# The raw weight-part differences t1 and t3 of the MLP's down products move from the Pool engine to the Vector engine

A Trainium2 kernel in raw Bass, reviewed for correctness before it was run.

## The reference

~~~python
import math
import jax
import jax.numpy as jnp
from jax import lax
import numpy as np
D_MODEL = 1024
BATCH = 1
SEQ = 512
DEPTH = 1
HG_HEADS = 4
HG_DK = 128
HG_DV = 128
HG_K = HG_HEADS * HG_DK
HG_V = HG_HEADS * HG_DV
HG_CHUNK = 64
NSA_HEADS = 8
NSA_KV = 2
NSA_DH = 64
NSA_HPG = NSA_HEADS // NSA_KV
NSA_Q = NSA_HEADS * NSA_DH
NSA_KVW = NSA_KV * NSA_DH
CMP_BLOCK = 32
CMP_STRIDE = 16
CMP_HID = 128
SEL_BLOCK = 64
SEL_TOPK = 8
WINDOW = 512
Q_BLOCK = 128
FORCE_BONUS = 1000.0
REL_BUCKETS = 32
REL_MAX_DIST = 1024
D_FF = 4 * D_MODEL
EPS = 1e-6
NEG_BIG = -1e30
_SPLITS = (HG_K, HG_K, HG_V, HG_V, NSA_Q, NSA_KVW, NSA_KVW, NSA_KVW, NSA_KVW, NSA_KVW, NSA_KVW, 3 * NSA_HEADS, D_MODEL, D_MODEL)
IN_COLS = sum(_SPLITS)
kernel_name = "hybrid_hgrn2_nsa_block"
def rms_norm(x, gain):
    xf = x.astype(jnp.float32)
    xf = xf * lax.rsqrt(jnp.mean(xf * xf, axis=-1, keepdims=True) + EPS)
    return xf.astype(x.dtype) * gain
def rel_bucket(dist):
    max_exact = REL_BUCKETS // 2
    d = jnp.maximum(dist, 0)
    df = jnp.maximum(d, 1).astype(jnp.float32)
    large = max_exact + (jnp.log(df / max_exact) / math.log(REL_MAX_DIST / max_exact) * (REL_BUCKETS - max_exact)).astype(jnp.int32)
    return jnp.where(d < max_exact, d, jnp.minimum(large, REL_BUCKETS - 1))
def masked_softmax(s, valid, axis):
    s = jnp.where(valid, s.astype(jnp.float32), NEG_BIG)
    p = jax.nn.softmax(s, axis=axis)
    return jnp.where(valid, p, 0.0)
def hgrn2_mixer(q, f_logit, i_in, g, lb, out_gain):
    dt = q.dtype
    B, S, _ = q.shape
    nc = S // HG_CHUNK
    z = f_logit.astype(jnp.float32)
    lbf = lb.astype(jnp.float32)
    log_f = jnp.logaddexp(jnp.log(lbf), jnp.log1p(-lbf) + jax.nn.log_sigmoid(z))
    k = (1.0 - lbf) * jax.nn.sigmoid(-z)
    def chunks(t, d):
        return t.astype(jnp.float32).reshape(B, nc, HG_CHUNK, HG_HEADS, d).transpose(1, 0, 3, 2, 4)
    xs = (chunks(q, HG_DK), chunks(k, HG_DK), chunks(log_f, HG_DK), chunks(i_in, HG_DV))
    causal = jnp.tril(jnp.ones((HG_CHUNK, HG_CHUNK), dtype=bool))[:, :, None]
    def step(state, inp):
        qb, kb, gb, vb = inp
        b = jnp.cumsum(gb, axis=2)
        diff = b[:, :, :, None, :] - b[:, :, None, :, :]
        decay = jnp.exp(jnp.where(causal, diff, -jnp.inf))
        scores = jnp.einsum('bhtd,bhsd,bhtsd->bhts', qb, kb, decay)
        o = jnp.einsum('bhtd,bhdv->bhtv', qb * jnp.exp(b), state) + jnp.einsum('bhts,bhsv->bhtv', scores, vb)
        b_last = b[:, :, -1:, :]
        new_state = jnp.exp(b_last[:, :, 0, :, None]) * state + jnp.einsum('bhsd,bhsv->bhdv', kb * jnp.exp(b_last - b), vb)
        return new_state, o
    state0 = jnp.zeros((B, HG_HEADS, HG_DK, HG_DV), jnp.float32)
    _, o = lax.scan(step, state0, xs)
    o = o.transpose(1, 0, 3, 2, 4).reshape(B, S, HG_HEADS, HG_DV)
    o = rms_norm(o, out_gain.astype(jnp.float32)) * jax.nn.silu(g.astype(jnp.float32).reshape(B, S, HG_HEADS, HG_DV))
    return o.reshape(B, S, HG_V).astype(dt)
def nsa_mixer(q, k_c, v_c, k_s, v_s, k_w, v_w, gate_logit, qk_gain, cmp_pos, cmp_w1, cmp_b1, cmp_w2, rel_bias):
    dt = q.dtype
    B, S, _ = q.shape
    G, HPG, DH = NSA_KV, NSA_HPG, NSA_DH
    scale = DH ** -0.5
    q = rms_norm(q.reshape(B, S, G, HPG, DH), qk_gain[0]).transpose(0, 2, 3, 1, 4)
    gates = jax.nn.sigmoid(gate_logit.astype(jnp.float32)).reshape(B, S, G, HPG, 3).transpose(0, 2, 3, 1, 4)
    def heads(t):
        return t.reshape(B, S, G, DH).transpose(0, 2, 1, 3)
    k_s = rms_norm(heads(k_s), qk_gain[2])
    v_s = heads(v_s)
    k_w = rms_norm(heads(k_w), qk_gain[3])
    v_w = heads(v_w)
    n_cmp = (S - CMP_BLOCK) // CMP_STRIDE + 1
    cmp_tok = np.arange(n_cmp)[:, None] * CMP_STRIDE + np.arange(CMP_BLOCK)[None, :]
    def compress(t, j):
        blk = heads(t)[:, :, cmp_tok] + cmp_pos[j]
        blk = blk.reshape(B, G, n_cmp, CMP_BLOCK * DH)
        return jax.nn.gelu(blk @ cmp_w1[j] + cmp_b1[j]) @ cmp_w2[j]
    k_cmp = rms_norm(compress(k_c, 0), qk_gain[1])
    v_cmp = compress(v_c, 1)
    cmp_end = jnp.asarray(cmp_tok[:, -1], jnp.int32)
    n_sel = S // SEL_BLOCK
    sel_start = np.arange(n_sel) * SEL_BLOCK
    overlap = jnp.asarray(((cmp_tok[:, 0][:, None] < sel_start[None, :] + SEL_BLOCK) & (cmp_tok[:, -1][:, None] >= sel_start[None, :])).astype(np.float32))
    sel_start_j = jnp.asarray(sel_start, jnp.int32)
    k_blk = k_s.reshape(B, G, n_sel, SEL_BLOCK, DH)
    v_blk = v_s.reshape(B, G, n_sel, SEL_BLOCK, DH)
    n_top = min(SEL_TOPK, n_sel)
    bi = jnp.arange(B)[:, None, None, None]
    gi = jnp.arange(G)[None, :, None, None]
    g6 = jnp.arange(G)[None, :, None, None, None, None]
    h6 = jnp.arange(HPG)[None, None, :, None, None, None]
    jj = jnp.arange(n_sel, dtype=jnp.int32)
    k_wp = jnp.pad(k_w, ((0, 0), (0, 0), (WINDOW, 0), (0, 0)))
    v_wp = jnp.pad(v_w, ((0, 0), (0, 0), (WINDOW, 0), (0, 0)))
    bias_gh = rel_bias.reshape(REL_BUCKETS, G, HPG).transpose(1, 2, 0)
    def block(qi):
        start = qi * Q_BLOCK
        qb = lax.dynamic_slice_in_dim(q, start, Q_BLOCK, axis=3)
        gb = lax.dynamic_slice_in_dim(gates, start, Q_BLOCK, axis=3)
        t = start + jnp.arange(Q_BLOCK, dtype=jnp.int32)
        dist_c = t[:, None] - cmp_end[None, :]
        s_c = jnp.einsum('bghqd,bgcd->bghqc', qb, k_cmp) * scale + bias_gh[:, :, rel_bucket(dist_c)]
        p_c = masked_softmax(s_c, dist_c >= 0, -1)
        o_c = jnp.einsum('bghqc,bgcd->bghqd', p_c, v_cmp)
        imp = jnp.einsum('bghqc,cj->bgqj', p_c, overlap)
        j_cur = t // SEL_BLOCK
        forced = (jj[None, :] == 0) | (jj[None, :] == j_cur[:, None]) | (jj[None, :] == j_cur[:, None] - 1)
        imp = jnp.where(sel_start_j[None, :] <= t[:, None], imp + FORCE_BONUS * forced, -1.0)
        _, idx = lax.top_k(imp, n_top)
        k_g = k_blk[bi, gi, idx]
        v_g = v_blk[bi, gi, idx]
        pos = idx[..., None] * SEL_BLOCK + jnp.arange(SEL_BLOCK, dtype=jnp.int32)
        dist_s = t[None, None, :, None, None] - pos
        bias_s = bias_gh[g6, h6, rel_bucket(dist_s)[:, :, None]]
        s_s = jnp.einsum('bghqd,bgqnkd->bghqnk', qb, k_g) * scale + bias_s
        p_s = masked_softmax(s_s, (dist_s >= 0)[:, :, None], (-2, -1))
        o_s = jnp.einsum('bghqnk,bgqnkd->bghqd', p_s, v_g)
        kw = lax.dynamic_slice_in_dim(k_wp, start, WINDOW + Q_BLOCK, axis=2)
        vw = lax.dynamic_slice_in_dim(v_wp, start, WINDOW + Q_BLOCK, axis=2)
        key_pos = start - WINDOW + jnp.arange(WINDOW + Q_BLOCK, dtype=jnp.int32)
        dist_w = t[:, None] - key_pos[None, :]
        valid_w = (dist_w >= 0) & (dist_w < WINDOW) & (key_pos[None, :] >= 0)
        s_w = jnp.einsum('bghqd,bgkd->bghqk', qb, kw) * scale + bias_gh[:, :, rel_bucket(dist_w)]
        p_w = masked_softmax(s_w, valid_w, -1)
        o_w = jnp.einsum('bghqk,bgkd->bghqd', p_w, vw)
        return gb[..., 0:1] * o_c + gb[..., 1:2] * o_s + gb[..., 2:3] * o_w
    out = lax.map(block, jnp.arange(S // Q_BLOCK))
    return out.transpose(1, 0, 4, 2, 3, 5).reshape(B, S, NSA_Q).astype(dt)
def setup_inputs(seed: int = 0) -> dict:
    key = jax.random.key(seed)
    ks = jax.random.split(key, 17)
    f32 = jnp.float32
    def nrm(k, shape, scale):
        return jax.random.normal(k, shape, f32) * scale
    def gain(k, shape):
        return 1.0 + 0.02 * jax.random.normal(k, shape, f32)
    return {
        "x": nrm(ks[0], (BATCH, SEQ, D_MODEL), 1.0),
        "rel_bias": nrm(ks[1], (REL_BUCKETS, NSA_HEADS), 0.5),
        "hg_lb_logits": nrm(ks[2], (DEPTH, HG_K), 0.5),
        "norm_mix": gain(ks[3], (DEPTH, D_MODEL)),
        "w_in": nrm(ks[4], (DEPTH, D_MODEL, IN_COLS), D_MODEL ** -0.5),
        "hg_out_gain": gain(ks[5], (DEPTH, HG_DV)),
        "nsa_qk_gain": gain(ks[6], (DEPTH, 4, NSA_DH)),
        "cmp_pos": nrm(ks[7], (DEPTH, 2, CMP_BLOCK, NSA_DH), 0.02),
        "cmp_w1": nrm(ks[8], (DEPTH, 2, CMP_BLOCK * NSA_DH, CMP_HID), (CMP_BLOCK * NSA_DH) ** -0.5),
        "cmp_b1": nrm(ks[9], (DEPTH, 2, CMP_HID), 0.01),
        "cmp_w2": nrm(ks[10], (DEPTH, 2, CMP_HID, NSA_DH), CMP_HID ** -0.5),
        "w_branch_a": nrm(ks[11], (DEPTH, HG_V, D_MODEL), HG_V ** -0.5),
        "w_branch_b": nrm(ks[12], (DEPTH, NSA_Q, D_MODEL), NSA_Q ** -0.5),
        "w_out": nrm(ks[13], (DEPTH, D_MODEL, D_MODEL), D_MODEL ** -0.5),
        "norm_mlp": gain(ks[14], (DEPTH, D_MODEL)),
        "w_up": nrm(ks[15], (DEPTH, D_MODEL, D_FF), D_MODEL ** -0.5),
        "w_down": nrm(ks[16], (DEPTH, D_FF, D_MODEL), 0.5 * D_FF ** -0.5),
    }
def reference(x, rel_bias, hg_lb_logits, norm_mix, w_in, hg_out_gain, nsa_qk_gain, cmp_pos, cmp_w1, cmp_b1, cmp_w2, w_branch_a, w_branch_b, w_out, norm_mlp, w_up, w_down):
    lb_cum = jnp.cumsum(jax.nn.softmax(hg_lb_logits.astype(jnp.float32), axis=0), axis=0)
    lower_bounds = lb_cum - lb_cum[0:1]
    offsets = np.cumsum(_SPLITS)[:-1].tolist()
    for l in range(DEPTH):
        h = rms_norm(x, norm_mix[l])
        (hq, hf, hi, hg, nq, kc, vc, ksl, vsl, kwn, vwn, ngate, gate_a, gate_b) = jnp.split(h @ w_in[l], offsets, axis=-1)
        y_a = hgrn2_mixer(hq, hf, hi, hg, lower_bounds[l], hg_out_gain[l]) @ w_branch_a[l]
        y_b = nsa_mixer(nq, kc, vc, ksl, vsl, kwn, vwn, ngate, nsa_qk_gain[l], cmp_pos[l], cmp_w1[l], cmp_b1[l], cmp_w2[l], rel_bias) @ w_branch_b[l]
        mixed = jax.nn.sigmoid(gate_a) * y_a + jax.nn.sigmoid(gate_b) * y_b
        x = x + mixed @ w_out[l]
        h = rms_norm(x, norm_mlp[l])
        x = x + jnp.square(jax.nn.relu(h @ w_up[l])) @ w_down[l]
    return x
_drawn_inputs = setup_inputs
def setup_inputs(seed=0):
    import zlib
    import numpy as np
    out = dict(_drawn_inputs(seed))
    spreads = {}
    factors = {'norm_mix': 3.583,
     'hg_out_gain': 7.643,
     'nsa_qk_gain': 8.0,
     'cmp_pos': 35.0,
     'cmp_b1': 57.837,
     'norm_mlp': 15.783,
     'rel_bias': 5.58}
    for name, (base, spread) in spreads.items():
        noise = np.random.default_rng([zlib.crc32(name.encode()), seed]).standard_normal(out[name].shape)
        drawn = base * np.exp(spread * noise) if base else spread * noise
        out[name] = jnp.asarray(drawn.astype(out[name].dtype))
    for name, factor in factors.items():
        out[name] = (out[name] * factor).astype(out[name].dtype)
    return out
~~~

## The kernel before

This version passed the check below.

Parts that the change does not touch are left out, as marked.

~~~python
from contextlib import ExitStack
import numpy as np
import concourse.bass as bass
from concourse import mybir
F32 = mybir.dt.float32
F32R = mybir.dt.float32r
U8 = mybir.dt.uint8
ACT = mybir.ActivationFunctionType
ALU = mybir.AluOpType
AX_X = mybir.AxisListType.X
P = 128
D = 1024
S = 512
KT = D // P
ST = S // P
HG = 4
NH = 8
DH = 64
NCMP = 31
FF = 4096
EPS = 1e-6
BIG = 1e30
CW = 1024
NRAW = 4
NSPLIT = 2
LEVELS = [1, 2, 4, 8, 16, 32, 64, 128, 256]
SC_LEVEL = [12, 16, 20, 24, 28, 30, 32]
SC_128 = 32
TW = 640
CHUNKS = [f"{a}{h}" for h in range(HG) for a in "fq"] + [f"i{c}" for c in range(4)]
# ... lines 31 to 34 left out
N_STRAIGHT = len(CHUNKS)
QUARTERS = 4
UP_T = FF // P // QUARTERS
PAIRS = UP_T // 2
N_CHUNKS = N_STRAIGHT + QUARTERS * 2 * UP_T
AT = {name: n for n, name in enumerate(CHUNKS)}
FIRST = N_STRAIGHT % 4 + 4
FORMS = ["u11", "u12", "u22", "s1", "s3", "s2", "s4"]
PRODUCTS = [("s1", "t1", "c"), ("u11", "b11", "a"), ("s3", "t3", "b"), ("s4", "b22", "c"), ("s2", "t2", "b"),
            ("u12", "b21", "a"), ("u22", "t4", "b")]
SPLITS = [part for _, part, _ in PRODUCTS]
PLAIN = [part for part in SPLITS if part[0] == "b"]
SUMS = [part for part in SPLITS if part[0] == "t"]
RAW_PARTS = ["b12", "b11", "b22", "b21"]
STEPS = UP_T + 2 * len(SPLITS)
POOL_HI = 4
SMALL = 55
N_CONSTS = 5
NT = 32
LAG = 3
VALUES = LAG + 2
GB_AFTER = {3: "gb2", 8: "gb3", 12: "gb4", 20: "gb5", 28: "gb6", 33: "gb7"}
GATE_AT = {7: "gb2", 11: "gb3", 15: "gb4", 23: "gb5", 31: "gb6"}
GB7_AT = {32: (0, 3), 33: (3, 6), 34: (6, 8)}
MCOLS = 280
WARM = 16
X_PARTS = [(0, 1), (1, 2), (2, 4), (4, 6), (6, 8)]
NM = [3, 3, 2]
def build_block(nc, xT, w, oh, masks, ident_in, small_in, w2, rel, scratch, skewed, out):
    with ExitStack() as ctx:
# ... lines 65 to 67 left out
        def sem(name):
            return ctx.enter_context(nc.semaphore(name))
# ... lines 70 to 161 left out
        bank = [ctx.enter_context(nc.psum_tensor(f"bank{n}", [P, 512], F32)) for n in range(8)]
# ... lines 163 to 199 left out
        tok_copied = sem("tok_copied")
        o_done = sem("o_done")
        o_free = sem("o_free")
        g_sig = sem("g_sig")
        gs_ready = sem("gs_ready")
        raw_copied = sem("raw_copied")
        normed = sem("normed")
        oa_f, oa_hi, oa_lo = sem("oa_f"), sem("oa_hi"), sem("oa_lo")
        raw_high, raw_low = sem("raw_high"), sem("raw_low")
        cexp, csum = sem("cexp"), sem("csum")
        hraw_ready, folded = sem("hraw_ready"), sem("folded")
        gel_ready, cmp_out, kcn_ready, vc_ready = (sem(n) for n in ("gel_ready", "cmp_out", "kcn_ready", "vc_ready"))
        part_hi, part_lo, k_ready = sem("part_hi"), sem("part_lo"), sem("k_ready")
        cv_done, cv_kept, cv_placed = sem("cv_done"), sem("cv_kept"), sem("cv_placed")
        cst_done, cst_kept = sem("cst_done"), sem("cst_kept")
        cs_done, cs_shift, cp_ready, cp_scaled, cpT_done, cpT_copied = (
            sem(n) for n in ("cs_done", "cs_shift", "cp_ready", "cp_scaled", "cpT_done", "cpT_copied"))
        s_done = [sem("s_done0"), sem("s_done1")]
        s_shift = [sem("s_shift0"), sem("s_shift1")]
        p_scaled = [sem("p_scaled0"), sem("p_scaled1")]
        t_done = [sem("t_done0"), sem("t_done1")]
        pt_ready = [sem("pt_ready0"), sem("pt_ready1")]
        pv_done = [sem("pv_done0"), sem("pv_done1")]
        p_exp, w_ready, ob_hi, ob_lo = (sem(n) for n in ("p_exp", "w_ready", "ob_hi", "ob_lo"))
        gate_sig = sem("gate_sig")
        mix_f, mix_hi, mix_lo = sem("mix_f"), sem("mix_hi"), sem("mix_lo")
        x2_ready, x2_sq, sq_sum = sem("x2_ready"), sem("x2_sq"), sem("sq_sum")
        m_landed = [sem(f"m_landed{n}") for n in range(8)]
        up_low, plain_low, sum_low = sem("up_low"), sem("plain_low"), sem("sum_low")
        split_hi, pool_hi = sem("split_hi"), sem("pool_hi")
        pool_sums, dve_sums = sem("pool_sums"), sem("dve_sums")
        relu_d, u_done, s_made = sem("relu_d"), sem("u_done"), sem("s_made")
        form_hi, form_low = sem("form_hi"), sem("form_low")
        a_read, b_read, c_read, tot_read = sem("a_read"), sem("b_read"), sem("c_read"), sem("tot_read")
        m_stat, m_rs = sem("m_stat"), sem("m_rs")
        sums_final = sem("sums_final")
        x_turned, xt_kept, xt_added = sem("x_turned"), sem("xt_kept"), sem("xt_added")
        first_half_out = sem("first_half_out")
        y_ready, y_out = sem("y_ready"), sem("y_out")
        users = ["f2", "q2", "f3", "q3"]
        users = users + ["kc", "vc", "ks", "kw", "nq0", "nq1", "nq2", "nq3", "st_q2", "st_q3", "g0", "g1", "g2", "cmp_k", "g3", "st_kc", "ga0", "cmp_v", "ga1", "ga2",
                          "ga3"]
        users += ["ga4", "ga5", "ga6", "ga7", "gb0", "gb1"]
        users += ["pad1"] * (len(users) % 2)
        for n in range(2, KT):
            users += [f"gb{n}", f"pad{n}"]
        N_PADS = sum(name.startswith("pad") for name in users)
        FIRST_PAD = next(name for name in users if name.startswith("pad"))
        users += [f"wo{n}" for n in range(KT)]
        USE = {name: n for n, name in enumerate(users)}
        U0 = len(users)
        OWN_BANK = {"st_ks": 2, "st_kw": 3, "st_q0": 4, "st_q1": 5}
        def bank_of(name):
            return bank[OWN_BANK[name] if name in OWN_BANK else USE[name] % 2]
        def score_bank(t, g):
            return bank[((2, 3), (1, 7))[t % 2][g]]
        def p_tile(t, g, n):
            return p_ring[t % 4][:, g, 0:n] if t % 4 < 3 else p_last[g][:, 0:n]
        PARTS = ["q0", "q1", "ks", "q2", "kw", "q3"]
        PART = {name: n for n, name in enumerate(PARTS)}
        def part_source(name):
# ... lines 261 to 266 left out
        def part_bank(name):
            return bank[6 + PART[name] % 2]
        cst_bank = [bank[7], bank[4]]
        cv_bank = [bank[6], bank[4], bank[5], bank[7]]
        cv_kept_at = [None, gates[1][:, 5, :], gates[1][:, 6, :], gates[1][:, 7, :]]
        def x_part(a, b):
            return bass.AP(tensor=xT.tensor, offset=a * P * S, ap=[[(b - a) * S, P], [S, b - a], [1, S]])
        def w1_quarter(n):
            return bass.AP(tensor=w.tensor, offset=P * CW + n * P * 256, ap=[[256, P], [1, 256]])
        def step_of(q, part, half):
            return STEPS * q + UP_T + 2 * SPLITS.index(part) + half
        def used(n):
            return N_STRAIGHT + n + 1
        def split_slot(n):
            s = n % 4
            if s < 2:
                return wsp[:, 0, (N_STRAIGHT + s) % NSPLIT, :], wsp[:, 1, (N_STRAIGHT + s) % NSPLIT, :]
            return wsp2[:, 0, s - 2, :], wsp2[:, 1, s - 2, :]
        def slot_free(n):
            return N_STRAIGHT + n - NSPLIT + 1 if n < 2 else N_STRAIGHT if n < 4 else used(n - 4)
        def m_raw(s):
            return wraw[:, (N_STRAIGHT + s) % NRAW, :] if s < 4 else wraw2[:, s - 4, :]
        def part_raw(part, half):
            return m_raw(2 * RAW_PARTS.index(part) + half)
        def up_in(q, t):
            return m_landed[t], 16 * (2 * q + 1)
        def part_in(q, part, half):
            return m_landed[2 * RAW_PARTS.index(part) + half], 16 * (2 * q + 2)
        def sum_at(part, half):
            return part_raw("b12", half) if part == "t3" else t_sum[:, half, :]
        def pool_sum(q, part, half):
            return 4 * q + 2 * ("t1", "t3").index(part) + half + 1
        def dve_sum(q, part, half):
            return 4 * q + 2 * ("t2", "t4").index(part) + half + 1
        def plain_count(q, part, half):
            return 2 * len(PLAIN) * q + 2 * PLAIN.index(part) + half + 1
        def sum_count(q, part, half):
            return 2 * len(SUMS) * q + 2 * SUMS.index(part) + half + 1
        def z_bank(t):
            return bank[t % 4]
        acc = {"a": (bank[4], bank[5]), "b": (bank[2], bank[3]), "c": (bank[6], bank[7])}
        def forms(tile, pair, first, n):
            k = FORMS.index(first)
            return tile[:, pair, k:k + n, :].rearrange("p f t -> p (f t)")
        block = ctx.enter_context(nc.Block())
        @block.sync
        def _(sp):
            def load(c, slot):
                sp.dma_start(wraw[:, slot, :], w[c]).then_inc(w_landed[slot], 16)
            load(0, 0)
            for n, (a, b) in enumerate(X_PARTS):
                sp.dma_start(x0[:, a:b, :], x_part(a, b)).then_inc(x_in[n], 16)
            for n in range(4):
                q = slice(256 * n, 256 * n + 256)
                sp.dma_start(wraw[:, 1, q], w1_quarter(n)).then_inc(w1_in[n], 16)
            for c in range(2, FIRST):
                if c >= NRAW:
                    sp.wait_ge(w_split, c - NRAW + 1)
                load(c, c % NRAW)
                if c == 2:
                    for dst, src in ((relx[0:32, :], rel), (ohs[:], oh),
                                     (ident[:], ident_in), (cst[:, 144:336], w2), (mask_f[:], masks)):
                        sp.dma_start(dst, src).then_inc(consts_in, 16)
            with sp.Fori(0, (N_STRAIGHT - FIRST) // 4) as i:
                for j in range(4):
                    sp.wait_ge(w_split, 4 * i + (FIRST + j - NRAW + 1))
                    load(4 * i + (FIRST + j), (FIRST + j) % NRAW)
            def load_up(q, t):
                if q == 0 and t < 4:
                    sp.wait_ge(w_split, N_STRAIGHT + t - NRAW + 1)
                elif q == 0:
                    sp.wait_ge(w_used, N_STRAIGHT)
                else:
                    part, half = RAW_PARTS[t // 2], t % 2
                    if part == "b12":
                        sp.wait_ge(sum_low, sum_count(q - 1, "t3", half))
                    else:
                        sp.wait_ge(plain_low, plain_count(q - 1, part, half))
                    if part in ("b22", "b21"):
                        sp.wait_ge(dve_sums, dve_sum(q - 1, {"b22": "t2", "b21": "t4"}[part], half))
                sp.dma_start(m_raw(t), w[N_STRAIGHT + 2 * UP_T * q + t]).then_inc(m_landed[t], 16)
            def load_part(q, s):
                sp.wait_ge(up_low, UP_T * q + s + 1)
                sp.dma_start(m_raw(s), w[N_STRAIGHT + 2 * UP_T * q + UP_T + s]).then_inc(m_landed[s], 16)
            for q in range(QUARTERS):
                for t in range(UP_T):
                    load_up(q, t)
                for s in range(UP_T):
                    load_part(q, s)
            for n, (t, h) in enumerate(((2, 1), (3, 1), (0, 1), (1, 1), (0, 0), (1, 0), (2, 0), (3, 0))):
                sp.wait_ge(y_ready, n + 1)
                sp.dma_start(out[t, h], fin[:, n, :]).then_inc(y_out, 16)
            sp.wait_ge(y_out, 16 * 8)
        @block.gpsimd
        def _(pool):
            def split(c, raw, two):
                pool.tensor_scalar(whi[:, two, :], wraw[:, raw, :], 1.0, 0.0, ALU.mult, ALU.add).then_inc(w_hi, 1)
                pool.wait_ge(w_hi, c + 1)
                pool.tensor_tensor(wlo[:, two, :], wraw[:, raw, :], whi[:, two, :].bitcast(F32),
                                   ALU.subtract).then_inc(w_split, 1)
            def split_straight(c):
                pool.wait_ge(w_landed[c % NRAW], 16 * (c // NRAW + (c % NRAW != 1)))
                if c >= NSPLIT:
                    pool.wait_ge(w_used, c - NSPLIT + 1)
                split(c, c % NRAW, c % NSPLIT)
            pool.wait_ge(w_landed[0], 16)
            for half in range(2):
                c = slice(512 * half, 512 * half + 512)
                pool.tensor_scalar(whi[:, 0, c], wraw[:, 0, c], 1.0, 0.0, ALU.mult, ALU.add).then_inc(
                    half_split, 1)
                pool.wait_ge(half_split, 2 * half + 1)
                pool.tensor_tensor(wlo[:, 0, c], wraw[:, 0, c], whi[:, 0, c].bitcast(F32), ALU.subtract).then_inc(
                    half_split, 1)
            pool.wait_ge(half_split, 4)
            pool.sem_inc(w_hi, 1)
            pool.sem_inc(w_split, 1)
            for n in range(4):
                q = slice(256 * n, 256 * n + 256)
                pool.wait_ge(w1_hi, n + 1)
                pool.tensor_tensor(wlo[:, 1, q], wraw[:, 1, q], whi[:, 1, q].bitcast(F32), ALU.subtract).then_inc(
                    w1_lo, 1)
            pool.wait_ge(w1_lo, 4)
# ... lines 389 to 391 left out
            pool.sem_inc(w_hi, 1)
            pool.tensor_tensor(wlo[:, 0, :], wraw[:, 2, :], whi[:, 0, :].bitcast(F32), ALU.subtract).then_inc(w_split, 1)
            for c in range(3, AT["gb2"] + 1):
                split_straight(c)
            def scale(t):
                gi, qb = divmod(t, 4)
                i, b = divmod(gi, 2)
                n = (qb + 1) * P
                pool.wait_ge(w_ready, t + 1)
                for g in range(2):
                    p_ = p_tile(t, g, n)
                    c = 3 * (4 * g + i) + 1 + b
                    pool.tensor_scalar(p_, p_, rinv[:, t % 4, g:g + 1], gate3[:, qb, c:c + 1], ALU.mult, ALU.mult
                                       ).then_inc(p_scaled[g], 1)
            for t in range(NT + 2):
                if t < NT:
                    scale(t)
                if t in GB_AFTER:
                    split_straight(AT[GB_AFTER[t]] + 1)
            for c in range(AT["gb7"] + 2, N_STRAIGHT):
                split_straight(c)
            def split_up(q, t):
                n = STEPS * q + t
                hi, lo = split_slot(n)
                if q == 0 and t < POOL_HI:
                    pool.wait_ge(*up_in(q, t))
                    pool.wait_ge(w_used, slot_free(n))
                    pool.tensor_scalar(hi, m_raw(t), 1.0, 0.0, ALU.mult, ALU.add).then_inc(pool_hi, 1)
                    pool.wait_ge(pool_hi, t + 1)
                else:
                    pool.wait_ge(split_hi, n + 1 - POOL_HI)
                pool.tensor_tensor(lo, m_raw(t), hi.bitcast(F32), ALU.subtract).then_inc(up_low, 1)
            def first_sum(q, half):
                pool.wait_ge(*part_in(q, "b12", half))
                pool.wait_ge(*part_in(q, "b11", half))
                if q:
                    pool.wait_ge(sum_low, sum_count(q - 1, "t4", half))
                pool.tensor_tensor(sum_at("t1", half), part_raw("b12", half), part_raw("b11", half), ALU.subtract
                                   ).then_inc(pool_sums, 1)
            def third_sum(q, half):
                pool.wait_ge(*part_in(q, "b22", half))
                pool.wait_ge(pool_sums, pool_sum(q, "t1", half))
                pool.tensor_tensor(sum_at("t3", half), part_raw("b22", half), part_raw("b12", half), ALU.subtract
                                   ).then_inc(pool_sums, 1)
            def split_plain(q, part, half):
                n = step_of(q, part, half)
                hi, lo = split_slot(n)
                pool.wait_ge(split_hi, n + 1 - POOL_HI)
                pool.tensor_tensor(lo, part_raw(part, half), hi.bitcast(F32), ALU.subtract).then_inc(plain_low, 1)
            def end_sums():
                pool.wait_ge(a_read, QUARTERS)
                for i in range(2):
                    pool.tensor_tensor(sum21[:, i, :], sum21[:, i, :], sum1[:, i, :], ALU.add).then_inc(sums_final, 1)
                for i in range(2):
                    pool.tensor_tensor(sum5[:, i, :], sum5[:, i, :], sum1[:, i, :], ALU.add).then_inc(sums_final, 1)
                pool.wait_ge(b_read, 3 * (QUARTERS - 1) + 1)
                for i in range(2):
                    pool.tensor_tensor(sum7[:, i, :], sum1[:, i, :], sum7[:, i, :], ALU.subtract
                                       ).then_inc(sums_final, 1)
            for q in range(QUARTERS):
                for t in range(UP_T):
                    split_up(q, t)
                    if t in (5, 6):
                        first_sum(q, t - 5)
                for half in range(2):
                    third_sum(q, half)
                for part in PLAIN:
                    if q == QUARTERS - 1 and part == "b21":
                        end_sums()
                    for half in range(2):
                        split_plain(q, part, half)
        @block.tensor
        def _(pe):
            def take(name):
                c = AT[name]
                pe.wait_ge(w_split, c + 1)
                return whi[:, c % NSPLIT, :], wlo[:, c % NSPLIT, :]
            def claim(name):
                n = USE[name]
                if n >= 2:
                    pe.wait_ge(free[n % 2], n // 2)
                return bank[n % 2]
            def three(out_, wh, wl, mh, ml, first, last):
                pe.matmul(out_, wh, mh, start=first, stop=False)
                pe.matmul(out_, wh, ml, start=False, stop=False)
                return pe.matmul(out_, wl, mh, start=False, stop=last)
            def project(name, hi=None, lo=None, each_k=None):
                hi = hhi if hi is None else hi
                lo = hlo if lo is None else lo
                wh, wl = take(name)
                to = claim(name)
                for k in range(KT):
                    if each_k is not None:
                        each_k(k)
                    c = slice(k * P, k * P + P)
                    last = three(to[:], wh[:, c], wl[:, c], hi[:, k, :], lo[:, k, :], k == 0, k == KT - 1)
# ... lines 488 to 905 left out
            def part_split(q, part, half):
                if part in PLAIN:
                    pe.wait_ge(plain_low, plain_count(q, part, half))
                else:
                    pe.wait_ge(sum_low, sum_count(q, part, half))
            def product(q, form, part, to, start):
                for half in range(2):
                    part_split(q, part, half)
                    for pair in (2 * half, 2 * half + 1):
                        if part == "t1":
                            pe.wait_ge(form_low, 4 * (PAIRS * q + pair) + 2)
                        for i in range(2):
# ... lines 918 to 924 left out
            for q in range(QUARTERS):
# ... lines 926 to 930 left out
                if q:
                    pe.wait_ge(tot_read, q)
                product(q, "s1", "t1", "c", q == 0)
                if end:
                    pe.wait_ge(form_low, 16 * q + 12)
                    turn_x((0, 1), 0)
                if q == 0:
                    pe.wait_ge(m_rs, 1)
                product(q, "u11", "b11", "a", q == 0)
                pe.wait_ge(form_low, 16 * q + 16)
                product(q, "s3", "t3", "b", True)
                if end:
                    pe.wait_ge(xt_kept, 2)
                    turn_x((2, 3), 0)
                pe.wait_ge(c_read, q + 1)
                product(q, "s4", "b22", "c", False)
                if end:
                    pe.wait_ge(xt_added, 2)
# ... lines 949 to 957 left out
                if not end:
                    product(q, "u22", "t4", "b", False)
            for half in range(2):
                part_split(QUARTERS - 1, "t4", half)
            for i in range(2):
                for pair in range(PAIRS):
                    last = pair_of_tiles(QUARTERS - 1, "u22", "t4", pair, i, acc["b"][i][:], False)
                last.then_inc(first_half_out, 1)
        @block.scalar
        def _(act):
# ... lines 968 to 1228 left out
            def mix_high(n):
                act.wait_ge(mix_f, n + 1)
                act.activation(hhi[:, n, :], bank[2 + 2 * n % 4][:], ACT.Copy).then_inc(mix_hi, 1)
            for n in range(4):
                g_ = gates[n % 2][:, 4 * (n // 2):4 * (n // 2) + 4, :]
                act.activation(g_, g_, ACT.Sigmoid).then_inc(gate_sig, 1)
                if n == 2:
                    mix_high(0)
            for n in range(1, KT):
                mix_high(n)
            act.preload_act_table_set("natural_log_exp_and_others")
            for n in range(KT):
                act.wait_ge(x2_ready, n + 1)
                act.activation(ghi[:, n, :], x2[:, n, :], ACT.Copy, scale=g_mlp[:, n:n + 1]).then_inc(h_hi, 1)
                if n >= 2:
                    act.wait_ge(sq_sum, n - 1)
                act.activation(sq[:, n % 2, :], x2[:, n, :], ACT.Square).then_inc(x2_sq, 1)
            def split_high(n):
                q, m = divmod(n, STEPS)
                if q == QUARTERS:
                    return
                if m < UP_T:
                    act.wait_ge(*up_in(q, m))
                    source = m_raw(m)
                else:
                    part, half = SPLITS[(m - UP_T) // 2], m % 2
                    if part in PLAIN:
                        act.wait_ge(*part_in(q, part, half))
                        source = part_raw(part, half)
                    elif part in ("t1", "t3"):
                        act.wait_ge(pool_sums, pool_sum(q, part, half))
                        source = sum_at(part, half)
                    else:
                        act.wait_ge(dve_sums, dve_sum(q, part, half))
                        source = sum_at(part, half)
                act.wait_ge(w_used, slot_free(n))
                act.activation(split_slot(n)[0], source, ACT.Copy).then_inc(split_hi, 1)
            def relu(q, t):
                g = UP_T * q + t
                act.wait_ge(w_used, used(STEPS * q + t))
                if g == 0:
                    act.wait_ge(sq_sum, KT)
                if g >= 2:
                    act.wait_ge(u_done, g - 1)
                act.activation(r_ring[:, t % 2, :], z_bank(t)[:], ACT.Relu).then_inc(relu_d, 1)
            def high_of_even(q, t):
                act.wait_ge(u_done, UP_T * q + t + 1)
                act.activation(forms(fhi, t // 2, "u11", 1), ue[:, 0:256], ACT.Copy).then_inc(form_hi, 1)
            def high_of_odd(q, t):
                pair = PAIRS * q + t // 2
                act.wait_ge(s_made, 2 * pair + 1)
                act.activation(forms(fhi, t // 2, "s1", 2), z_bank(t - 1)[:], ACT.Copy).then_inc(form_hi, 1)
                act.wait_ge(s_made, 2 * pair + 2)
                act.activation(forms(fhi, t // 2, "u12", 2), z_bank(t)[:], ACT.Copy).then_inc(form_hi, 1)
                act.activation(forms(fhi, t // 2, "s2", 2), s24[:], ACT.Copy).then_inc(form_hi, 1)
            for q in range(QUARTERS):
                for t in range(UP_T):
                    relu(q, t)
                    split_high(STEPS * q + t + 4)
                    if t % 2 == 0:
                        high_of_even(q, t)
# ... lines 1290 to 1302 left out
        def _(dve):
# ... lines 1304 to 1318 left out
            for k in range(KT):
                dve.wait_ge(x_hi, k + 1)
                dve.scalar_tensor_tensor(hlo[:, k, :], x0[:, k, :], g_mix[:, k:k + 1], hhi[:, k, :].bitcast(F32),
                                         ALU.mult, ALU.subtract).then_inc(x_lo, 1)
            for n in range(1, 4):
                dve.wait_ge(x2_sq, n + 1)
# ... lines 1325 to 1430 left out
            def low(j):
                dve.wait_ge(raw_high, j + 1)
                dve.tensor_tensor(raw_lo[:, j, :], (kc_raw, vc_raw)[j][:], raw_hi[:, j, :].bitcast(F32),
                                  ALU.subtract).then_inc(raw_low, 1)
            def raw(name, to, done):
                scaled(name, to)
# ... lines 1437 to 1439 left out
            for j in range(2):
# ... lines 1441 to 1443 left out
                last = dve.tensor_tensor(xsp[j][:, :, 1, NCMP:32], pos_, xsp[j][:, :, 0, NCMP:32].bitcast(F32),
                                         ALU.subtract)
            last.then_inc(set_up, 1)
            raw("kc", kc_raw[:], blocks_in)
# ... lines 1448 to 1488 left out
            def part_low(name):
                dve.wait_ge(part_hi, PART[name] + 1)
                for g in range(2):
                    own, other = slice(64 * g, 64 * g + 64), slice(64 - 64 * g, 128 - 64 * g)
                    to = part_tiles(name, 1)[g][own if name[0] == "k" else other, :]
                    last = dve.tensor_tensor(to, part_bank(name)[own, :],
                                             part_tiles(name, 0)[g][own, :].bitcast(F32), ALU.subtract)
                last.then_inc(part_lo, 1)
            gate_g(0)
# ... lines 1498 to 1526 left out
            def oa_low(h):
                dve.wait_ge(oa_hi, h + 1)
                dve.tensor_tensor(oalo[:, h, :], o_ring[:, h % 2, :], oahi[:, h, :].bitcast(F32),
                                  ALU.subtract).then_inc(oa_lo, 1)
            for h in range(HG):
                if h:
# ... lines 1533 to 1550 left out
            def c_shift(qb):
# ... lines 1552 to 1565 left out
                link(dve.tensor_reduce(mc, pcv, AX_X, ALU.min))
                link(dve.tensor_tensor(pcv, pcv, by_head(mc).broadcast_to([P, NH, nc_]), ALU.subtract))
                dve.sem_inc(cs_shift, 1)
                dve.tensor_scalar(okc, mc, BIG / 10, None, ALU.is_lt)
# ... lines 1570 to 1614 left out
            def out_low(i):
                dve.wait_ge(ob_hi, i + 1)
                dve.tensor_tensor(oblo[:, i, :], bank[6][:], obhi[:, i, :].bitcast(F32),
                                  ALU.subtract).then_inc(ob_lo, 1)
                if i < 3:
                    dve.wait_ge(cv_kept, 3)
# ... lines 1621 to 1643 left out
            def mix_low(n):
                dve.wait_ge(mix_hi, n + 1)
                dve.tensor_tensor(hlo[:, n, :], bank[2 + 2 * n % 4][:], hhi[:, n, :].bitcast(F32),
                                  ALU.subtract).then_inc(mix_lo, 1)
            for n in range(KT):
                dve.wait_ge(gate_sig, 2 if n < 4 else 4)
# ... lines 1650 to 1657 left out
            def g_low(n):
                dve.wait_ge(h_hi, n + 1)
                dve.scalar_tensor_tensor(glo[:, n, :], x2[:, n, :], g_mlp[:, n:n + 1], ghi[:, n, :].bitcast(F32),
                                         ALU.mult, ALU.subtract).then_inc(g_lo, 1)
            for n in range(KT):
                dve.wait_ge(w_used, AT[f"wo{n}"] + 1)
# ... lines 1664 to 1672 left out
                dve.sem_inc(sq_sum, 1)
            def even_tile(q, t):
                g, z = UP_T * q + t, z_bank(t)
                first = 4 * (PAIRS * q + t // 2)
                dve.wait_ge(relu_d, g + 1)
                dve.tensor_tensor(ue[:], z[:], r_ring[:, t % 2, :], ALU.mult).then_inc(u_done, 1)
                dve.wait_ge(u_done, g + 1)
                dve.tensor_tensor(z[:, 256:512], ue[:, 0:256], ue[:, 256:512], ALU.subtract)
                dve.wait_ge(form_hi, first + 1)
                dve.tensor_tensor(forms(flo, t // 2, "u11", 1), ue[:, 0:256],
                                  forms(fhi, t // 2, "u11", 1).bitcast(F32), ALU.subtract).then_inc(form_low, 1)
            def odd_tile(q, t):
                g, ze, zo = UP_T * q + t, z_bank(t - 1), z_bank(t)
                pair = PAIRS * q + t // 2
                dve.wait_ge(relu_d, g + 1)
                dve.tensor_tensor(zo[:], zo[:], r_ring[:, t % 2, :], ALU.mult).then_inc(u_done, 1)
                dve.wait_ge(u_done, g + 1)
                link(dve.tensor_tensor(ze[:, 0:256], zo[:, 256:512], ue[:, 256:512], ALU.add))
                dve.tensor_tensor(s24[:, 0:256], ze[:, 0:256], ue[:, 0:256], ALU.subtract).then_inc(s_made, 1)
                dve.wait_ge(s_made, 2 * pair + 1)
                dve.tensor_tensor(s24[:, 256:512], zo[:, 0:256], s24[:, 0:256], ALU.subtract).then_inc(s_made, 1)
                for n, (first, source) in enumerate((("s1", ze), ("u12", zo), ("s2", s24))):
                    dve.wait_ge(form_hi, 4 * pair + 2 + n)
                    dve.tensor_tensor(forms(flo, t // 2, first, 2), source[:],
                                      forms(fhi, t // 2, first, 2).bitcast(F32), ALU.subtract).then_inc(form_low, 1)
            def low_of_sum(q, part, half):
                n = step_of(q, part, half)
                hi, lo = split_slot(n)
                dve.wait_ge(split_hi, n + 1 - POOL_HI)
                dve.tensor_tensor(lo, sum_at(part, half), hi.bitcast(F32), ALU.subtract).then_inc(sum_low, 1)
            def second_sum(q, half):
                dve.wait_ge(*part_in(q, "b22", half))
                dve.wait_ge(sum_low, sum_count(q, "t1", half))
                dve.tensor_tensor(sum_at("t2", half), part_raw("b22", half), t_sum[:, half, :], ALU.subtract
                                  ).then_inc(dve_sums, 1)
            def fourth_sum(q, half):
                dve.wait_ge(*part_in(q, "b21", half))
                dve.wait_ge(sum_low, sum_count(q, "t2", half))
                dve.tensor_tensor(sum_at("t4", half), part_raw("b21", half), t_sum[:, half, :], ALU.subtract
                                  ).then_inc(dve_sums, 1)
            def keep(q, part, to, total, done):
                dve.wait_ge(w_used, used(step_of(q, part, 1)))
                for i in range(2):
                    if q == 0:
                        last = dve.tensor_copy(total[:, i, :], acc[to][i][:])
                    else:
                        last = dve.tensor_tensor(total[:, i, :], total[:, i, :], acc[to][i][:], ALU.add)
                last.then_inc(done, 1)
            def take_off(q):
                for total, to in ((sum5, "c"), (sum1, "a")):
                    for i in range(2):
                        last = dve.tensor_tensor(total[:, i, :], total[:, i, :], acc[to][i][:], ALU.subtract)
                last.then_inc(tot_read, 1)
            def x_added(total, r0, final, turned):
                dve.wait_ge(sums_final, final)
                dve.wait_ge(x_turned, turned)
                for i in range(2):
                    dve.scalar_tensor_tensor(total[:, i, :], total[:, i, :], r2[:, r0 + i:r0 + i + 1], bank[i][:],
                                             ALU.mult, ALU.add).then_inc(xt_added, 1)
            def result(n, total, r0, i, rest):
                dve.scalar_tensor_tensor(fin[:, n, :], total, r2[:, r0 + i:r0 + i + 1], rest[:, i, :],
                                         ALU.mult, ALU.add).then_inc(y_ready, 1)
            for q in range(QUARTERS):
                end = q == QUARTERS - 1
                for t in range(UP_T):
                    (odd_tile if t % 2 else even_tile)(q, t)
                    if t == 1 and q:
                        take_off(q)
                    if t in (5, 6):
                        low_of_sum(q, "t1", t - 5)
                for half in range(2):
                    low_of_sum(q, "t3", half)
                keep(q, "t1", "c", sum5, c_read)
                for half in range(2):
                    second_sum(q, half)
                keep(q, "b11", "a", sum1, a_read)
                low_of_sum(q, "t2", 0)
                keep(q, "t3", "b", sum7, b_read)
                low_of_sum(q, "t2", 1)
                for half in range(2):
                    fourth_sum(q, half)
                if end:
                    dve.wait_ge(m_rs, 1)
                    x_added(sum21, 2, 2, 2)
                    x_added(sum5, 2, 4, 3)
                    dve.wait_ge(w_used, used(step_of(q, "b22", 1)))
                    dve.wait_ge(sums_final, 6)
                    for i in range(2):
                        link(dve.tensor_tensor(sum7[:, i, :], sum7[:, i, :], acc["c"][i][:], ALU.add))
                low_of_sum(q, "t4", 0)
                keep(q, "t2", "b", sum67, b_read)
                low_of_sum(q, "t4", 1)
                if not end:
                    keep(q, "t4", "b", sum21, b_read)
            x_added(sum7, 0, 6, 4)
            dve.wait_ge(b_read, 3 * QUARTERS - 1)
            dve.wait_ge(xt_added, 6)
            for i in range(2):
                result(i, sum67[:, i, :], 2, i, sum5)
            for i in range(2):
                result(2 + i, sum67[:, i, :], 0, i, sum7)
# ... lines 1774 to 1864 left out
def kernel(**inputs):
# ... lines 1866 to 1870 left out
    aps = {n[3:]: nc.dram_tensor(n, a.shape, mybir.dt.from_np(a.dtype), kind="ExternalInput").ap()
           for n, a in arrays.items()}
    scratch = nc.dram_tensor("bias_lines", (NH, TW), F32, kind="Internal").ap()
    skewed = nc.dram_tensor("bias_skewed", (NH, P, S), F32, kind="Internal").ap()
    out = nc.dram_tensor("out", (ST, 2, P, 512), F32, kind="ExternalOutput").ap()
# ... lines 1876 to 1879 left out
~~~

## The change

The MLP's down products need four differences of raw weight parts. Pool made t1 and t3, and the Vector engine made t2 and t4. The change makes all four on the Vector engine. `first_sum` and `third_sum` are placed among the up tiles of each quarter, the semaphore becomes `odd_sums`, and the reload of the b11 slots gains a wait for the new reader.

~~~diff
--- before.py
+++ after.py
@@ -226,9 +226,9 @@
         x2_ready, x2_sq, sq_sum = sem("x2_ready"), sem("x2_sq"), sem("sq_sum")
         m_landed = [sem(f"m_landed{n}") for n in range(8)]
         up_low, plain_low, sum_low = sem("up_low"), sem("plain_low"), sem("sum_low")
         split_hi, pool_hi = sem("split_hi"), sem("pool_hi")
-        pool_sums, dve_sums = sem("pool_sums"), sem("dve_sums")
+        odd_sums, dve_sums = sem("odd_sums"), sem("dve_sums")
         relu_d, u_done, s_made = sem("relu_d"), sem("u_done"), sem("s_made")
         form_hi, form_low = sem("form_hi"), sem("form_low")
         a_read, b_read, c_read, tot_read = sem("a_read"), sem("b_read"), sem("c_read"), sem("tot_read")
         m_stat, m_rs = sem("m_stat"), sem("m_rs")
@@ -293,9 +293,9 @@
         def part_in(q, part, half):
             return m_landed[2 * RAW_PARTS.index(part) + half], 16 * (2 * q + 2)
         def sum_at(part, half):
             return part_raw("b12", half) if part == "t3" else t_sum[:, half, :]
-        def pool_sum(q, part, half):
+        def odd_sum(q, part, half):
             return 4 * q + 2 * ("t1", "t3").index(part) + half + 1
         def dve_sum(q, part, half):
             return 4 * q + 2 * ("t2", "t4").index(part) + half + 1
         def plain_count(q, part, half):
@@ -341,8 +341,10 @@
                     if part == "b12":
                         sp.wait_ge(sum_low, sum_count(q - 1, "t3", half))
                     else:
                         sp.wait_ge(plain_low, plain_count(q - 1, part, half))
+                    if part == "b11":
+                        sp.wait_ge(odd_sums, odd_sum(q - 1, "t1", half))
                     if part in ("b22", "b21"):
                         sp.wait_ge(dve_sums, dve_sum(q - 1, {"b22": "t2", "b21": "t4"}[part], half))
                 sp.dma_start(m_raw(t), w[N_STRAIGHT + 2 * UP_T * q + t]).then_inc(m_landed[t], 16)
             def load_part(q, s):
@@ -420,20 +422,8 @@
                     pool.wait_ge(pool_hi, t + 1)
                 else:
                     pool.wait_ge(split_hi, n + 1 - POOL_HI)
                 pool.tensor_tensor(lo, m_raw(t), hi.bitcast(F32), ALU.subtract).then_inc(up_low, 1)
-            def first_sum(q, half):
-                pool.wait_ge(*part_in(q, "b12", half))
-                pool.wait_ge(*part_in(q, "b11", half))
-                if q:
-                    pool.wait_ge(sum_low, sum_count(q - 1, "t4", half))
-                pool.tensor_tensor(sum_at("t1", half), part_raw("b12", half), part_raw("b11", half), ALU.subtract
-                                   ).then_inc(pool_sums, 1)
-            def third_sum(q, half):
-                pool.wait_ge(*part_in(q, "b22", half))
-                pool.wait_ge(pool_sums, pool_sum(q, "t1", half))
-                pool.tensor_tensor(sum_at("t3", half), part_raw("b22", half), part_raw("b12", half), ALU.subtract
-                                   ).then_inc(pool_sums, 1)
             def split_plain(q, part, half):
                 n = step_of(q, part, half)
                 hi, lo = split_slot(n)
                 pool.wait_ge(split_hi, n + 1 - POOL_HI)
@@ -450,12 +440,8 @@
                                        ).then_inc(sums_final, 1)
             for q in range(QUARTERS):
                 for t in range(UP_T):
                     split_up(q, t)
-                    if t in (5, 6):
-                        first_sum(q, t - 5)
-                for half in range(2):
-                    third_sum(q, half)
                 for part in PLAIN:
                     if q == QUARTERS - 1 and part == "b21":
                         end_sums()
                     for half in range(2):
@@ -1255,9 +1241,9 @@
                     if part in PLAIN:
                         act.wait_ge(*part_in(q, part, half))
                         source = part_raw(part, half)
                     elif part in ("t1", "t3"):
-                        act.wait_ge(pool_sums, pool_sum(q, part, half))
+                        act.wait_ge(odd_sums, odd_sum(q, part, half))
                         source = sum_at(part, half)
                     else:
                         act.wait_ge(dve_sums, dve_sum(q, part, half))
                         source = sum_at(part, half)
@@ -1699,8 +1685,17 @@
                 n = step_of(q, part, half)
                 hi, lo = split_slot(n)
                 dve.wait_ge(split_hi, n + 1 - POOL_HI)
                 dve.tensor_tensor(lo, sum_at(part, half), hi.bitcast(F32), ALU.subtract).then_inc(sum_low, 1)
+            def first_sum(q, half):
+                dve.wait_ge(*part_in(q, "b12", half))
+                dve.wait_ge(*part_in(q, "b11", half))
+                dve.tensor_tensor(sum_at("t1", half), part_raw("b12", half), part_raw("b11", half), ALU.subtract
+                                  ).then_inc(odd_sums, 1)
+            def third_sum(q, half):
+                dve.wait_ge(*part_in(q, "b22", half))
+                dve.tensor_tensor(sum_at("t3", half), part_raw("b22", half), part_raw("b12", half), ALU.subtract
+                                  ).then_inc(odd_sums, 1)
             def second_sum(q, half):
                 dve.wait_ge(*part_in(q, "b22", half))
                 dve.wait_ge(sum_low, sum_count(q, "t1", half))
                 dve.tensor_tensor(sum_at("t2", half), part_raw("b22", half), t_sum[:, half, :], ALU.subtract
@@ -1737,10 +1732,15 @@
                 for t in range(UP_T):
                     (odd_tile if t % 2 else even_tile)(q, t)
                     if t == 1 and q:
                         take_off(q)
+                    if t in (4, 5):
+                        first_sum(q, t - 4)
                     if t in (5, 6):
                         low_of_sum(q, "t1", t - 5)
+                    if t == 6:
+                        third_sum(q, 0)
+                        third_sum(q, 1)
                 for half in range(2):
                     low_of_sum(q, "t3", half)
                 keep(q, "t1", "c", sum5, c_read)
                 for half in range(2):
~~~

## The check

The check is the build for the chip, then a run in the instruction-level simulator with its race detector on. The run must end, and the outputs must be finite and agree with the reference within bounds. The ways it can end:

A. it passes
B. a data race: two accesses to the same memory (SBUF, PSUM or DRAM) that nothing orders, a PSUM bank conflict among them
C. a semaphore race: a wait that different increments can meet, or an increment or clear that is not ordered with a wait and can change what the wait sees
D. deadlock or hang: instructions wait on each other for ever, whether the build finds the cycle, the simulator stops, or the run times out
E. NaN or inf turns up in an output or on the way
F. wrong values: finite, but they differ from the reference by more than the check allows
G. a read of memory that was never written or still holds another tile's data, or an access out of bounds
H. the build refuses the kernel: no space, an operand or instruction that the hardware rules do not allow, or a check of the builder such as low-precision accumulation
I. the chip stops the program with an error

## The review, before the run

**Constants.** `UP_T` = 4096/128/4 = 8 and `STEPS` = 8 + 14 = 22. `SPLITS` is t1, b11, t3, b22, t2, b21, t4, so t1 is steps 8 and 9 of a quarter, b11 is 10 and 11, and t3 is 12 and 13.

**Least trusted: where `first_sum` sits against ACT's order.**
- ACT runs `relu(q, t)`, then `split_high(STEPS * q + t + 4)`, then `high_of_even(q, t)` when t is even.
- At q=0, t=4 the argument is 8. That gives m=8, which is not below `UP_T`, so part is t1 and half is 0.
- ACT therefore stops at `act.wait_ge(odd_sums, odd_sum(q, part, half))` with value 1, before it issues `high_of_even(0, 4)`.
- The only increments of `odd_sums` are now on the Vector engine. The first is `first_sum(q, t - 4)` under `if t in (4, 5)`, which comes after `(odd_tile if t % 2 else even_tile)(q, t)`.
- `even_tile(0, 4)` has first = 4·(0+2) = 8 and executes `dve.wait_ge(form_hi, first + 1)`, a wait for 9.
- Each pair gives four `form_hi` increments, one from the even tile and three from the odd. Pairs 0 and 1 give 8, and the ninth is `high_of_even(0, 4)`.

ACT thus waits for `odd_sums` ≥ 1 before making the ninth `form_hi`. The Vector engine waits for `form_hi` ≥ 9 before making the first `odd_sums`. Both streams are in order and nothing else increments either semaphore, so the cycle is closed.

The old code had no such cycle. Pool made t1 after `split_up(q, 5)`, which needs `split_hi` ≥ 2 at q=0. ACT supplies that by t=1.

Tile 5 repeats the pattern. Step 9 waits for `odd_sums` 2 before `high_of_odd(0, 5)`, while `first_sum(0, 1)` follows `odd_tile(0, 5)`, which waits for those highs. Running `first_sum` before the tile of the same t, or one tile earlier, would break both cycles.

**Engines behind it.** `split_hi` stops at 4, from steps 4 to 7. Pool passes `split_up(0, 7)`, which needs 4, and stops at `split_plain(0, "b11", 0)`, which needs 10+1−4 = 7. PE never gets t1's low half. The Trainium skill's "Debugging Trainium Hangs" lists an unsatisfiable set of semaphore waits among the kernel-level causes of a hang.

**Checked and found safe:**
- `t_sum`, t4 to the next t1: the dropped `sum_low` wait is covered. The Vector engine has itself read t4, `low_of_sum` waited for ACT's read through `split_hi`, and several own-engine `u_done` waits follow before `first_sum`.
- b12 overwritten by t3: `third_sum` comes after `low_of_sum(q, "t1", 1)`. That waits for `split_hi`, which ACT gives only after `odd_sums` for t1 half 1.
- b11 reload: the new `sp.wait_ge(odd_sums, odd_sum(q - 1, "t1", half))` covers the moved reader, and `plain_low` covers ACT and Pool.
- b22 reload: `dve_sums` for t2 follows `third_sum` in Vector order. b12 reload waits for the low of t3.
- `third_sum` placement: t3 is step 12, which ACT reaches only after the t=7 call (step 11), so t=6 would be early enough.
- Inputs of `first_sum`: `load_part` up to slot 3 needs `up_low` 8q+4, which Pool reaches without t1.
- Counts: four `odd_sums` increments per quarter, in the order t1/0, t1/1, t3/0, t3/1, match `odd_sum`.
- Operands, shapes and the subtraction are unchanged, and both inputs are SBUF tiles that Pool subtracted before. Rounding and legality give no concern.

A race or wrong value would have to show before q=0, t=4. Up to there the Vector and ACT streams are as before, and Pool only lacks work that came later.

Chances: A 2%, B 2%, C 1%, D 93%, E 0.5%, F 0.5%, G 0.5%, H 0.5%, I 0%.

Forecast: D

## The result

The version deadlocked.

~~~text
DeadlockException: Deadlock detected!
simulate(): machine quiescent with 18 timeline(s) still parked — deadlock:
  core 0 I-244: parked on SemWait { wait: SyncWait { sync_type: semaphore, id: 225, ant_name: Some("sum_low"), wait_mode: sem_ge_imm, wait_value: Some(3), wait_reg: None }, receive_overhead_ns: 0 }
  core 0 I-4021: parked on SemWait { wait: SyncWait { sync_type: semaphore, id: 225, ant_name: Some("sum_low"), wait_mode: sem_ge_imm, wait_value: Some(1), wait_reg: None }, receive_overhead_ns: 12 }
  core 0 I-6085: parked on SemWait { wait: SyncWait { sync_type: semaphore, id: 228, ant_name: Some("odd_sums"), wait_mode: sem_ge_imm, wait_value: Some(1), wait_reg: None }, receive_overhead_ns: 4 }
  core 0 I-7606: parked on SemWait { wait: SyncWait { sync_type: semaphore, id: 233, ant_name: Some("form_hi"), wait_mode: sem_ge_imm, wait_value: Some(9), wait_reg: None }, receive_overhead_ns: 7 }
  core 0 I-7608: parked on DeviceAcquire { device: Engine { engine: DVE, component: WAIT_STAGE }, role: OTHER, parts: DeviceParts { mask: 65535, mode: 0 } }
  core 0 I-825: parked on SemWait { wait: SyncWait { sync_type: semaphore, id: 226, ant_name: Some("split_hi"), wait_mode: sem_ge_imm, wait_value: Some(7), wait_reg: None }, receive_overhead_ns: 35 }
  core 0 I-827: parked on DeviceAcquire { device: Engine { engine: Pool, component: WAIT_STAGE }, role: OTHER, parts: DeviceParts { mask: 65535, mode: 0 } }
  core 0 I-829: parked on DeviceAcquire { device: Engine { engine: Pool, component: WAIT_STAGE }, role: OTHER, parts: DeviceParts { mask: 65535, mode: 0 } }
  core 0 I-831: parked on DeviceAcquire { device: Engine { engine: Pool, component: WAIT_STAGE }, role: OTHER, parts: DeviceParts { mask: 65535, mode: 0 } }
  core 0 I-833: parked on DeviceAcquire { device: Engine { engine: Pool, component: WAIT_STAGE }, role: OTHER, parts: DeviceParts { mask: 65535, mode: 0 } }
  core 0 I-835: parked on DeviceAcquire { device: Engine { engine: Pool, component: WAIT_STAGE }, role: OTHER, parts: DeviceParts { mask: 65535, mode: 0 } }
  core 0 I-837: parked on DeviceAcquire { device: Engine { engine: Pool, component: WAIT_STAGE }, role: OTHER, parts: DeviceParts { mask: 65535, mode: 0 } }
  core 0 I-839: parked on DeviceAcquire { device: Engine { engine: Pool, component: WAIT_STAGE }, role: OTHER, parts: DeviceParts { mask: 65535, mode: 0 } }
  core 0 I-841: parked on DeviceAcquire { device: Engine { engine: Pool, component: WAIT_STAGE }, role: OTHER, parts: DeviceParts { mask: 65535, mode: 0 } }
  core
~~~

## The repair

A later version passed the same check. Against the failing version:

~~~diff
--- before.py
+++ after.py
@@ -1727,20 +1727,20 @@
             def result(n, total, r0, i, rest):
                 dve.scalar_tensor_tensor(fin[:, n, :], total, r2[:, r0 + i:r0 + i + 1], rest[:, i, :],
                                          ALU.mult, ALU.add).then_inc(y_ready, 1)
             for q in range(QUARTERS):
                 end = q == QUARTERS - 1
                 for t in range(UP_T):
                     (odd_tile if t % 2 else even_tile)(q, t)
                     if t == 1 and q:
                         take_off(q)
-                    if t in (4, 5):
-                        first_sum(q, t - 4)
+                    if t in (3, 4):
+                        first_sum(q, t - 3)
                     if t in (5, 6):
                         low_of_sum(q, "t1", t - 5)
                     if t == 6:
                         third_sum(q, 0)
                         third_sum(q, 1)
                 for half in range(2):
                     low_of_sum(q, "t3", half)
                 keep(q, "t1", "c", sum5, c_read)
                 for half in range(2):
~~~

## Why

**The fault.** The change makes t1 on the Vector engine, and places it in the up-tile loop after the tile of the same trip:

`(odd_tile if t % 2 else even_tile)(q, t)` … `if t in (4, 5):` / `first_sum(q, t - 4)`

**ACT, q=0, t=4, in code order:** `relu(q, t)`, then `split_high(STEPS * q + t + 4)`, then `high_of_even(q, t)`.
- `UP_T` is 8, so `split_high(8)` has m=8, which is the first step of t1 with half 0.
- It executes `act.wait_ge(odd_sums, odd_sum(q, part, half))` with value 1.
- `high_of_even(0, 4)`, which increments `form_hi`, comes after that wait.

**Vector engine, same trip, in code order:** `even_tile(0, 4)`, then `first_sum(0, 0)`.
- `even_tile` has `first` = 4·2 = 8 and executes `dve.wait_ge(form_hi, first + 1)`, a wait for 9.
- Each pair of tiles adds one `form_hi` in `high_of_even` and three in `high_of_odd`. Pairs 0 and 1 give 8, and the ninth is `high_of_even(0, 4)`.
- `first_sum(0, 0)`, the first increment of `odd_sums`, comes after that wait.

Each stream holds the other's increment behind its own wait. The message shows both ends: I-7606 on `form_hi` with value 9, and I-6085 on `odd_sums` with value 1. In the printed code only `even_tile(0, 4)` waits for `form_hi` 9. SP has a later wait for `odd_sums` 1 as well, but SP stands earlier, as shown next.

**The engines behind them** match by value.
- Steps 4 to 7 leave `split_hi` at 4. Pool stands at I-825 on 7, which is `split_plain(0, "b11", 0)`: 10 + 1 − 4.
- I-4021 waits for `sum_low` 1, the count of t1's first low half. That is PE in `part_split`.
- I-244 waits for `sum_low` 3, which is `sum_count(0, "t3", 0)`. That is SP in `load_up(1, 0)`, which comes before its `odd_sums` wait for b11.
- The `DeviceAcquire` entries are further DVE and Pool instructions waiting for their engine's `WAIT_STAGE`. They are consequences.

**The repair.** Its two changed lines are `if t in (3, 4):` and `first_sum(q, t - 3)`.
- Half 0 now follows `odd_tile(0, 3)`. That tile waits for `form_hi` 6, 7 and 8, which ACT makes without any `odd_sums`: its t=3 step is 7, an up tile. So `odd_sums` reaches 1 and ACT can go on to `high_of_even(0, 4)`.
- Half 1 now follows `even_tile(0, 4)`, which needs `relu_d` 5, from the `relu(0, 4)` ahead of step 8, and `form_hi` 9. ACT's step 9 at t=5 then finds `odd_sums` 2.
- With the old placement, half 1 followed `odd_tile(0, 5)`, which waits for `form_hi` 10 to 12. The run stopped before that trip. By reading, this was a second cycle if ACT calls `high_of_odd` after `split_high` in its trip; that call is among the lines left out.

The repair reverses the order that closed the cycle and removes no wait, so it is a cure. The later version passed the same check. The rest of the change (the SP wait for b11, `third_sum` at t=6, the rename) stays as it was and has no part in the fault.

**Not settled.** No run moved half 0 alone, so the need to move half 1 as well rests on the code. The tool's list is cut off, so the remaining parked timelines are not shown.

## On a chip

A chip would very likely hang too: ACT and the Vector engine each run their own stream and meet only through semaphores, so neither wait could be met and the execute would end in a timeout. This rests on the order of the code and on the Trainium skill's "Debugging Trainium Hangs", which lists unsatisfiable waits as a cause of kernel hangs; nothing was run on a chip.

## The review in hindsight

The review named the fault and the letter. The deciding step was to write out ACT's order within one trip and evaluate the argument of `split_high` at t=4: "That gives m=8, which is not below `UP_T`, so part is t1 and half is 0." Setting this beside `even_tile(0, 4)` and its wait for `form_hi` 9 closed the cycle.

The numbers it derived appear in the message: `odd_sums` 1, `form_hi` 9 and Pool's `split_hi` 7. PE's wait for t1's low half appears as `sum_low` 1. It did not list SP's wait for `sum_low` 3, which is only a consequence. Its suggestion of running `first_sum` "one tile earlier" is what the repair does.

The comparison with the old code was useful as well: Pool made t1 after `split_up(q, 5)`, which at q=0 waits for `split_hi` 2, so moving the work to the Vector engine brought in an order that had not existed before.

## What to carry to other kernels

When a producer moves from one engine to another, its place in the new in-order stream adds dependencies that no diff line shows: every wait ahead of it there must now be met first. For the first trip in which a consumer asks for the value, list both engines' waits and increments in code order with real counts. Where the consumer runs several steps ahead, as `split_high` does by 4, use the trip in which it asks, and check that no wait ahead of the producer needs something the consumer issues after its own wait.
